# A change to a kernel

A Trainium2 kernel in raw Bass. Each change is traced through the code before it is run; then its result is given, and at the end why.

## The inputs

From the reference program:

~~~python
D_MODEL = 1024
BATCH = 1
SEQ = 128
DEPTH = 2
DEC_BATCH = 1
DEC_SEQ = 256
PAST_LEN = 128
GRID_W = 64
HA = 4
DHA = 64
A_W = HA * 2 * DHA
POOL_WINDOWS = (2, 4, 8, 16)
POOL_G = 4
POOL_GC = 128
POOL_W = POOL_G * POOL_GC
HC = 8
KVC = 2
REPC = HC // KVC
DHC = 64
WINDOW = 128
C_W = HC * DHC
N_BRANCH = 3
BRANCH_W = 512
QBLK = 128
SPLITS = (A_W, A_W, A_W, POOL_W, C_W, KVC * DHC, KVC * DHC)
IN_W = sum(SPLITS)
ROPE_BASE = 10000.0
ROT_HALF = 32
D_FF = 2816
N_EXP = 8
TOP_K = 2
D_FF_E = 1408
N_DENSE = (DEPTH + 1) // 2
N_MOE = DEPTH // 2
EPS = 1e-6
NEG_INF = -1e30
kernel_name = "hybrid_diffusion_prefix_step"
F32 = jnp.float32
_drawn_inputs = setup_inputs
def setup_inputs(seed: int = 0) -> dict:
    key = jax.random.key(seed)
    ks = iter(jax.random.split(key, 40))
    def nrm(shape, scale=1.0):
        return jax.random.normal(next(ks), shape, F32) * scale
    def gain(shape):
        return 1.0 + nrm(shape, 0.05)
    D = D_MODEL
    return {
        "x_prompt": nrm((BATCH, SEQ, D)),
        "x_sample": nrm((DEC_BATCH, DEC_SEQ, D)),
        "cache_diff_k": nrm((DEC_BATCH, DEPTH, PAST_LEN, HA, 2, DHA)),
        "cache_diff_v": nrm((DEC_BATCH, DEPTH, PAST_LEN, HA, 2 * DHA)),
        "cache_win_k": nrm((DEC_BATCH, DEPTH, PAST_LEN, KVC, DHC)),
        "cache_win_v": nrm((DEC_BATCH, DEPTH, PAST_LEN, KVC, DHC)),
        "c": nrm((DEC_BATCH, D)),
        "c_ctx": nrm((D,)),
        "w_ada": nrm((DEPTH, D, 6 * D), 0.5 * D ** -0.5),
        "b_ada": nrm((DEPTH, 6 * D), 0.01),
        "norm1_g": gain((DEPTH, D)),
        "norm2_g": gain((DEPTH, D)),
        "w_in": nrm((DEPTH, D, IN_W), D ** -0.5),
        "w_gate": nrm((DEPTH, D, N_BRANCH * D), D ** -0.5),
        "lam_p": nrm((DEPTH, 4, DHA), 0.1),
        "subln_g": gain((DEPTH, 2 * DHA)),
        "w_pool": nrm((DEPTH, POOL_G, POOL_GC, POOL_GC), POOL_GC ** -0.5),
        "pool_scale": gain((DEPTH, POOL_W)),
        "sink": nrm((DEPTH, HC), 0.5),
        "w_branch": nrm((DEPTH, N_BRANCH, BRANCH_W, D), BRANCH_W ** -0.5),
        "w_out": nrm((DEPTH, D, D), D ** -0.5),
        "w_ff_gate": nrm((N_DENSE, D, D_FF), D ** -0.5),
        "w_ff_up": nrm((N_DENSE, D, D_FF), D ** -0.5),
        "w_ff_down": nrm((N_DENSE, D_FF, D), D_FF ** -0.5),
        "w_router": nrm((N_MOE, D, N_EXP), D ** -0.5),
        "w_ex_gate": nrm((N_MOE, N_EXP, D, D_FF_E), D ** -0.5),
        "w_ex_up": nrm((N_MOE, N_EXP, D, D_FF_E), D ** -0.5),
        "w_ex_down": nrm((N_MOE, N_EXP, D_FF_E, D), D_FF_E ** -0.5),
        "final_g": gain((D,)),
    }
def setup_inputs(seed=0):
    import zlib
    import numpy as np
    out = dict(_drawn_inputs(seed))
    spreads = {}
    factors = {'cache_win_k': 3.122,
     'cache_win_v': 3.073,
     'b_ada': 2.898,
     'subln_g': 4.454,
     'pool_scale': 4.079,
     'sink': 22.681,
     'norm2_g': 2.674}
    for name, (base, spread) in spreads.items():
        noise = np.random.default_rng([zlib.crc32(name.encode()), seed]).standard_normal(out[name].shape)
        drawn = base * np.exp(spread * noise) if base else spread * noise
        out[name] = __import__('jax').numpy.asarray(drawn.astype(out[name].dtype))
    for name, factor in factors.items():
        out[name] = (out[name] * factor).astype(out[name].dtype)
    return out
~~~

## The kernel

This version passes the check below. Parts that the changes do not touch are left out, as marked.

~~~python
import math
from contextlib import ExitStack
import numpy as np
import concourse.bass as bass
from concourse import mybir
F32 = mybir.dt.float32
F32R = mybir.dt.float32r
ALU = mybir.AluOpType
ACT = mybir.ActivationFunctionType
X = mybir.AxisListType.X
P = 128
D = 1024
KD = D // P
DEPTH = 2
BLK = 3
T = BLK * P
GRID_W = 64
HA, DHA = 4, 64
HC, KVC, DHC = 8, 2, 64
# ... lines 20 to 23 left out
IN_W = 3 * A_COLS + 512 + HC * DHC + 2 * KVC * DHC
# ... lines 25 to 32 left out
N_WIN = IN_W // 256
# ... lines 34 to 39 left out
CHUNKS = (512, 512, 384)
# ... lines 41 to 49 left out
assert ADA_AT[-1] == DEPTH * N_ADA // 2 and ADA_AT[4] % RING == 0 == sum(ADA_SLOTS[4:]) % RING
UNITS_AT = [ADA_AT[4] + N_MIX, ADA_AT[6] + 2 * N_MIX + N_HALF * UNIT]
BASE = (ADA_AT[2], UNITS_AT[0] + N_HALF * UNIT)
EARLY = ADA_SLOTS[0] - RING
ADA_STEPS = {2: tuple(range(10)), 3: tuple(range(10)), 4: (1, 3, 5, 7, 9, 10), 5: (1, 3, 5, 7, 9)}
# ... lines 55 to 64 stand in the diff
    ident = np.eye(P, dtype=np.float32)
    pool = np.zeros((P, 4, T + 2 * P), np.float32)
    def mean_minus_self(n, w):
        m = np.zeros((n, n), np.float32)
        for t in range(n):
            lo, hi = max(t - w // 2, 0), min(t + w - w // 2, n)
            m[lo:hi, t] = np.float32(1.0) / np.float32(hi - lo)
# ... lines 72 to 91 left out
    before = (q[:, None] < q[None, :]).astype(np.float32)
    slots = np.broadcast_to(np.arange(P, dtype=np.float32), (P, P))
# ... lines 94 to 100 left out
def prefix_step_kernel(nc, a, outs, const):
    y_prompt, y_sample, new_dk, new_dv, new_wk, new_wv = outs
    ctx = ExitStack()
    with ctx:
        top = [(nc.sbuf_base + 31) // 32 * 32]
        sb_end = nc.sbuf_base + nc.sbuf_bytes_remaining
        def at(name, cols, offset, dt=F32, shape=None):
            return nc.alloc_sbuf_tensor_at(name, [P] + list(shape or [cols]), dt, offset=offset)
        def place(name, shape, dt=F32):
            n = int(np.prod(shape)) * 4
            t = nc.alloc_sbuf_tensor_at(name, [P] + list(shape), dt, offset=top[0])
            top[0] += (n + 31) // 32 * 32
            return t
        def sem(name):
            return ctx.enter_context(nc.semaphore(name))
# ... lines 116 to 123 left out
        hhi = place("hhi", [KD, T], F32R)
        hlo_at = top[0]
        hlo = place("hlo", [KD, T], F32R)
# ... lines 127 to 130 left out
        oraw_at = top[0]
# ... lines 132 to 167 left out
        vtok = place("vtok", [BLK, 640])
        utok_at = top[0]
        utok = place("utok", [BLK, 512])
        qTA = place("qTA", [4, T])
# ... lines 172 to 178 stand in the diff
        pooled = at("pooled", 4 * T, utok_at, shape=[4, T])
        ebuf = at("ebuf", 4 * T, utok_at, shape=[2, 2, T])
        osq = at("osq", 4 * T, gbuf_at, shape=[4, T])
        ctxk = at("ctxk", 768, gbuf_at, shape=[768])
        kcd = at("kcd", 768, gbuf_at + 3072, shape=[BLK, 256])
        vrows = at("vrows", 2 * P, gbuf_at, shape=[DEPTH, P])
        lamrow = at("lamrow", 512, gbuf_at + 1024, shape=[DEPTH * 2, 2, DHA])
        lamprod = at("lamprod", 256, gbuf_at + 3072, shape=[DEPTH * 2, DHA])
# ... lines 187 to 210 left out
        NQ = MAX_TASKS + 2
        owner = at("owner", NQ * N_EXP, gbuf_at + 1536, shape=[NQ, N_EXP])
        by_task = at("by_task", BLK * NQ * N_EXP, gbuf_at + 1536 + 4 * NQ * N_EXP, shape=[BLK, NQ, N_EXP])
# ... lines 214 to 216 left out
        tk = at("tk", 6 * NQ, tk_at, shape=[6, NQ])
        rowx_at = tk_at + (24 * NQ + 31) // 32 * 32
        rowx = at("rowx", 2 * BLK * N_EXP, rowx_at, shape=[2, BLK, N_EXP])
        assert rowx_at + 8 * BLK * N_EXP <= oraw_at
# ... lines 221 to 227 stand in the diff
        mask = cst[:, C_MASK:C_ROPE].rearrange("p (i k) -> p i k", i=2)
        rope = cst[:, C_ROPE:C_TRI].rearrange("p (b c i) -> p b c i", b=2, c=2)
        tri = cst[:, C_TRI:C_POOL]
        ps = ctx.enter_context(nc.psum_tensor("ps", [P, 8, 512], F32))
# ... lines 232 to 234 left out
        hi_done, lo_done, mm_done = sem("hi_done"), sem("lo_done"), sem("mm_done")
# ... lines 236 to 242 left out
        sil_zeroed, silc_ready, pick_ready = sem("sil_zeroed"), sem("silc_ready"), sem("pick_ready")
        sqs_done, mod_done = sem("sqs_done"), sem("mod_done")
# ... lines 245 to 250 stand in the diff
        s_done, nmax_done, e_done, p_done = sem("s_done"), sem("nmax_done"), sem("e_done"), sem("p_done")
        tp_done, pt_evac, pv_done, o_evac = sem("tp_done"), sem("pt_evac"), sem("pv_done"), sem("o_evac")
# ... lines 253 to 281 left out
        def gate_slot(l, o, half, j):
            return BASE[l] + N_WIN + 6 * o + 3 * half + j + sum(ADA_SLOTS[2 * l + 2:2 * l + 2 + min(o, 2)])
# ... lines 284 to 294 left out
        def win_slot(l, s):
            return BASE[l] + s - (l == 0 and s < 3)
# ... lines 297 to 299 left out
        def ada_raw(n):
            if n < RING or n >= ADA_SLOTS[0]:
                return raw[:, n % RING, :]
            n -= RING
# ... lines 304 to 320 stand in the diff
            else:
                eng.wait_ge(raw_in[n % RING], more + 32 * raw_turn(n))
        block = ctx.enter_context(nc.Block())
        @block.sync
        def _(sp):
            def halves(n, dst, src, axis_cols=None):
                prior = n - RING if n >= ADA_SLOTS[0] + RING else n % RING if n >= ADA_SLOTS[0] else -1
                if prior in of_ada:
                    sp.wait_ge(mm_done, prior + 1)
                elif prior >= 0:
                    sp.wait_ge(lo_done, split_count(prior + 1))
                for i in range(2):
                    sp.dma_start(dst[i], src[i]).then_inc(early_in[n - RING] if RING <= n < ADA_SLOTS[0] else
                                                          raw_in[n % RING], 16)
            def k_by_cols(n, w, k, c0, width):
# ... lines 336 to 341 stand in the diff
                    d = raw[:, j, :].rearrange("p (w k c) -> p w k c", w=2, k=KD)
# ... lines 343 to 349 left out
                for dst, src in pieces:
                    sp.dma_start(dst, src).then_inc(raw_in[j], 16)
            def modulation(phase):
                for i in range(ADA_SLOTS[phase]):
                    l, c = divmod(ADA_AT[phase] + i, N_ADA // 2)
                    k_by_cols(ada_slot(phase, i), a["w_ada"][l], KD, 256 * c, 256)
# ... lines 356 to 359 left out
            for l in range(DEPTH):
# ... lines 361 to 367 stand in the diff
                    for half in range(2):
                        for j in range(2):
                            k_by_cols(gate_slot(l, o, half, j), a["w_gate"][l], KD,
                                      br * D + 512 * half + 256 * j, 256)
                        k_by_cols(branch_slot(l, o, half), a["w_branch"][l, br], 4, 512 * half, 512)
                for j in range(4):
                    k_by_cols(out_slot(l, j), a["w_out"][l], KD, 256 * j, 256)
                if l == 0:
                    n0 = UNITS_AT[l]
                    with sp.Fori(0, N_HALF) as u:
# ... lines 378 to 380 left out
                        for s in range(UNIT):
                            sp.wait_ge(lo_done, u * UNIT + split_count(n0 + s - RING + 1))
# ... lines 383 to 388 left out
            def expert_slot(w, s):
                j = s % MRAW
                if s < E_GU:
                    c, which, kh = s // 4, s % 4 // 2, s % 2
                    d = mraw[j][:, 0:E_USED[s]].rearrange("p (k c) -> p k c", k=4)
                    src = w[which][:, 4 * kh:4 * kh + 4, 512 * c:512 * c + CHUNKS[c]]
                else:
# ... lines 396 to 399 left out
                    src = w[2][:, f[0]:f[-1] + 1, :]
                sp.dma_start(d, src).then_inc(mraw_in[j], 16)
            for s in range(MRAW):
                if s < RING:
                    sp.wait_ge(lo_done, split_count(n0 + s - RING + 1))
                if s == RING:
                    sp.wait_ge(o_ready, 3 * DEPTH)
# ... lines 407 to 409 left out
            with sp.Fori(0, last) as q:
                w, after = [expert(sp.value_load(tasks[0:1, bass.ds(i, 1)], min_val=0, max_val=N_EXP - 1))
                            for i in (q, q + 1)]
                for s in range(MRAW, E_UNIT + MRAW):
                    sp.wait_ge(lo_done, q * E_UNIT + split_count(n0 + s - MRAW + 1))
                    expert_slot(w if s < E_UNIT else after, s % E_UNIT)
            w = expert(sp.value_load(tasks[0:1, bass.ds(last, 1)], min_val=0, max_val=N_EXP - 1))
            for s in range(MRAW, E_UNIT):
                sp.wait_ge(lo_done, last * E_UNIT + split_count(n0 + s - MRAW + 1))
# ... lines 419 to 494 left out
        def _(pe):
            def mm3(out, s, m, first, last, **kw):
                pe.matmul(out, s[0], m[0], start=first, stop=False, **kw)
                pe.matmul(out, s[0], m[1], start=False, stop=False, **kw)
                return pe.matmul(out, s[1], m[0], start=False, stop=last, **kw)
            def slot(n, k):
                return [w[:, n % RING, :].rearrange("p (k c) -> p k c", k=k) for w in (whi, wlo)]
            def ada_product(phase, i):
# ... lines 503 to 509 left out
                mm.then_inc(mm_done, 1)
            def ada_end(phase):
                n = 2 * ADA_SLOTS[phase]
                pe.wait_ge(ada_row, phase + 1)
                for c in range(2):
                    mm = pe.matmul(ps[:, 7, 256 + 32 * c:256 + 32 * c + n], adarow[:, c * P:(c + 1) * P], pick[:, 0:n],
                                   start=True, stop=True)
                mm.then_inc(ada_turned, 1)
# ... lines 518 to 538 left out
            def residual_turned(b):
                if b == 0:
                    pe.wait_ge(res_done, 16)
                for k in range(KD):
                    mm = pe.transpose(ps[:, 2 * b + k // 4, (k % 4) * P:(k % 4 + 1) * P],
# ... lines 544 to 594 stand in the diff
                pe.wait_ge(poolm_in, 16 * (l + 1))
                pe.wait_ge(tr_evac, N_TR * (l + 1))
                for g in range(4):
                    u = [utok[:, b, g * P:(g + 1) * P] for b in range(BLK)]
# ... lines 599 to 683 left out
            def wide(l, n, w, x):
# ... lines 685 to 698 left out
                mm.then_inc(mm_done, 1)
            def branch(l, o):
                for half in range(2):
                    i = 6 * l + 2 * o + half
                    for j in range(2):
                        n = gate_slot(l, o, half, j)
                        pe.wait_ge(lo_done, split_count(n + 1))
# ... lines 706 to 712 stand in the diff
                    n = branch_slot(l, o, half)
                    pe.wait_ge(lo_done, split_count(n + 1))
# ... lines 715 to 719 left out
                    w = slot(n, 4)
# ... lines 721 to 728 left out
                    mm.then_inc(mm_done, 1)
            def out_projection(l):
# ... lines 731 to 733 left out
                for half in range(2):
                    pe.wait_ge(merged_ready, 2 * l + half + 1)
                    for n in first:
                        if half == 0:
                            pe.wait_ge(lo_done, split_count(n + 1))
                        w = slot(n, KD)
                        for j in range(2):
# ... lines 741 to 743 left out
                            if half:
                                mm.then_inc((half_done, mm_done)[j], 1)
                for j in range(2, 4):
                    n = out_slot(l, j)
                    if l == 1 and j == 2:
                        pe.wait_ge(merge_done, 6 * DEPTH)
# ... lines 750 to 752 left out
                    pe.wait_ge(lo_done, split_count(n + 1))
# ... lines 754 to 931 left out
        def _(act):
            copy = ACT.Copy
            def hi(n):
                if n in of_ada:
                    return
                raw_wait(act, n)
                if n >= RING:
                    act.wait_ge(mm_done, n - RING + 1)
                act.activation(whi[:, n % RING, :], raw[:, n % RING, :], copy).then_inc(hi_done, 1)
            def ada_rows(phase):
                act.wait_ge(mm_done, ada_slot(phase, ADA_SLOTS[phase] - 1) + 1)
                act.activation(adarow[:, :], ps[:, 7, 0:256], copy).then_inc(ada_row, 1)
            def ada_end(phase):
                a0, a1 = ADA_AT[phase], ADA_AT[phase + 1]
                dst = turned[:, :, :, :].rearrange("p l n v -> p (l n v)")[:, 4 * a0:4 * a1]
                act.wait_ge(ada_turned, phase + 1)
                act.activation(dst.rearrange("p (i c v) -> p c i v", c=2, v=2),
                               ps[:, 7, 256:320].rearrange("p (c i v) -> p c i v", c=2, v=2)[:, :, 0:a1 - a0, :], copy
                               ).then_inc(ada_read, 1)
            def square(m0, m1):
                act.activation(macc[:, m0:m1, :], xT[:, m0:m1, :], ACT.Square).then_inc(sq_done, 1)
            def root(i):
                act.wait_ge(ssq_done, i + 1)
                act.activation(rcol[:, 0, :], ps[:, 4:4 + BLK, 0], ACT.Sqrt, scale=1.0 / D, bias=epsc[:, 0:1]).then_inc(rms_done, 1)
            def residual_turned(b):
                act.wait_ge(x2_tr, b + 1)
                act.activation(xtok2[:, b, :], ps[:, 2 * b:2 * b + 2, :].rearrange("p a c -> p (a c)"), copy).then_inc(x2_ev, 1)
            def modulate(i):
                l, which = i // 2, i % 2
                sh = (SH1, SH2)[which]
                for p in range(4):
# ... lines 963 to 967 left out
                    for v, t in ((0, slice(P, T)), (1, slice(0, P))):
                        act.activation(macc[:, k, t], macc[:, k, t], ACT.Identity,
                                       scale=amul[:, l, which, k, v:v + 1],
# ... lines 971 to 973 left out
                    if i < 3:
# ... lines 975 to 1011 stand in the diff
                    act.activation(kTA[:, 2 * ti - 4:2 * ti - 2, 0:T], src, copy).then_inc(tr_evac, 1)
                elif ti < 6:
                    act.activation(qTC[:, 2 * ti - 8:2 * ti - 6, :], src, copy, scale=DHC ** -0.5).then_inc(tr_evac, 1)
# ... lines 1015 to 1022 stand in the diff
                act.activation(pooled[:, :, :], ps[:, 4:8, 0:T], copy).then_inc(pool_ev, 1)
            def pool_out(l):
                act.wait_ge(pooly_mm, l + 1)
                for g in range(4):
                    x = act.activation(oraw[:, g, :], ps[:, 4 + g, 0:T], copy, scale=cols[:, l, R_PS + g:R_PS + g + 1])
                    x.then_inc(chain_p, 1)
                act.wait_ge(chain_p, 4 * (l + 1))
                act.activation(ohi[:, :, :], oraw[:, :, :], copy).then_inc(oh_done, 1)
            def attention(l, kind):
# ... lines 1032 to 1043 left out
                def pt_copy(i):
# ... lines 1045 to 1049 left out
                    act.activation(pt[:, n % 2, 0:nk], ps[:, 4 + n % 2, 0:nk], copy).then_inc(pt_evac, 1)
                def o_copy(h):
# ... lines 1052 to 1058 stand in the diff
                exps(0)
                for t in range(12):
                    if t + 1 < 12:
                        exps(t + 1)
                    if t >= 10 and kind == 0:
                        hi(gate_slot(l, kind + 1, 0, t - 10))
# ... lines 1065 to 1075 left out
                if kind == 0:
                    act.activation(osq[:, :, :], oraw[:, :, :], ACT.Square).then_inc(osq_done, 1)
                    act.wait_ge(oss_done, l + 1)
                    act.activation(osq[:, 3, :], ps[:, 4, 0:T], ACT.Sqrt, scale=1.0 / P, bias=epsc[:, 0:1]).then_inc(orms_done, 1)
                else:
                    o_high(l, kind)
            def o_high(l, kind):
                if kind == 0:
                    act.wait_ge(on_done, l + 1)
                act.wait_ge(mm_done, branch_slot(l, kind, 1) + 1)
                act.activation(ohi[:, :, :], oraw[:, :, :], copy).then_inc(oh_done, 1)
            def gate_out(l, o, half, j):
                n = gate_slot(l, o, half, j)
                act.wait_ge(mm_done, n + 1)
# ... lines 1090 to 1092 left out
                act.activation(gbuf[:, 2 * j:2 * j + 2, :], pair(gate_pair(l, n)), ACT.Tanh, scale=0.5).then_inc(gate_evac, 1)
            def units():
                n0 = UNITS_AT[0]
                with act.Fori(0, N_HALF) as u:
                    def unit_hi(s):
                        act.wait_ge(raw_in[s % RING], u * (32 * UNIT // RING) + 32 * raw_turn(n0 + s))
                        act.wait_ge(mm_done, u * UNIT + (n0 + s - RING + 1))
                        used = len(DOWN[s - GU]) * D if GU <= s < UNIT else SLOT
                        act.activation(whi[:, s % RING, 0:used], raw[:, s % RING, 0:used], copy).then_inc(hi_done, 1)
                    for s in range(UNIT):
                        unit_hi(s + 2)
                        if s < GU:
                            act.wait_ge(mm_done, u * UNIT + (n0 + s + 1))
# ... lines 1106 to 1122 left out
            def expert_task(q, more):
# ... lines 1124 to 1141 left out
                act.activation(ysb[:, 0:512], ps[:, 4, :], copy).then_inc(ya_ev, 1)
            def experts():
                act.activation(fin[:, 1, 0:1], epsc[:, :], copy).then_inc(ya_ev, 1)
# ... lines 1145 to 1160 left out
            for r, src in ((R_BADA, a["b_ada"]), (R_N1, a["norm1_g"]), (R_N2, a["norm2_g"]), (R_PS, a["pool_scale"]),
                           (R_SUB, a["subln_g"])):
                n = src.shape[1] // P
                act.dma_start(vrows[r:r + n, :, :], src.rearrange("l (r c) -> r l c", c=P)).then_inc(init_in, 16)
            for r, src in ((R_C, a["c"][0]), (R_CTX, a["c_ctx"]), (R_FIN, a["final_g"])):
                n = src.shape[0] // P
                act.dma_start(vrows[r:r + n, 0, :], src.rearrange("(r c) -> r c", c=P)).then_inc(init_in, 16)
# ... lines 1168 to 1174 left out
            act.activation(cols[:, 0, :], ps[:, 6, 0:R_END], copy).then_inc(v_ev, 1)
            act.activation(cols[:, 1, 0:R_C], ps[:, 6, P:P + R_C], copy).then_inc(v_ev, 1)
# ... lines 1177 to 1182 left out
            for b in range(BLK):
                act.wait_ge(x_tr, b + 1)
                act.activation(xT[:, :, b * P:(b + 1) * P],
                               ps[:, 2 * b:2 * b + 2, :].rearrange("p a (k t) -> p (a k) t", t=P), copy).then_inc(x_ev, 1)
# ... lines 1187 to 1191 left out
            ada_end(0)
            hi(win_slot(0, 0))
            act.wait_ge(mods_ready, 1)
            for l in range(DEPTH):
                b0 = BASE[l]
# ... lines 1197 to 1214 stand in the diff
                    if o:
                        attention(l, o - 1)
                    for half in range(2):
                        for j in range(2):
                            n = gate_slot(l, o, half, j)
                            hi(n + 2)
# ... lines 1221 to 1226 left out
                for half in range(2):
                    k = slice(4 * half, 4 * half + 4)
                    act.wait_ge(mm_done, gate_slot(l, 2, 1, 1) + 1)
                    act.wait_ge(merge_done, 6 * l + 5 + half)
                    act.activation(hhi[:, k, :], macc[:, k, :], copy, scale=0.5).then_inc(mh_done, 1)
                for j in range(4):
                    if l == 1 and j == 2:
                        act.wait_ge(g2_tr, 1)
                        act.activation(adarow[0:KD, :], ps[0:KD, 7, 0:2 * P], copy).then_inc(g2_ready, 1)
# ... lines 1236 to 1249 left out
                else:
                    act.wait_ge(rt_rows, 1)
                    act.activation(lrow[:, :], ps[:, 7, 0:T], copy).then_inc(lrow_ready, 1)
                    for b in range(BLK):
                        act.wait_ge(h2_tr, b + 1)
                        act.activation(h2tok[:, b, :], ps[:, 2 * b:2 * b + 2, :].rearrange("p a c -> p (a c)"), copy
                                       ).then_inc(h2_ev, 1)
# ... lines 1257 to 1263 stand in the diff
            def link(ins):
                count[0] += 1
                ins.then_inc(chain_v, 1)
                dve.wait_ge(chain_v, count[0])
            def lo(n):
                if n in of_ada:
                    return
                dve.wait_ge(hi_done, split_count(n + 1))
                dve.tensor_tensor(wlo[:, n % RING, :], raw[:, n % RING, :], whi[:, n % RING, :].bitcast(F32),
                                  ALU.subtract).then_inc(lo_done, 1)
# ... lines 1274 to 1295 left out
            def h_low(i, p):
                k = slice(2 * p, 2 * p + 2)
                dve.wait_ge(hf_done, 4 * i + p + 1)
                dve.tensor_tensor(hlo[:, k, :], macc[:, k, :], hhi[:, k, :].bitcast(F32), ALU.subtract).then_inc(h_ready, 1)
# ... lines 1300 to 1310 left out
            def modulations(l, c0, c1, norms, read):
                dve.wait_ge(ada_read, read)
                b = cols[:, l, R_BADA + c0:R_BADA + c1].unsqueeze(2).to_broadcast([P, c1 - c0, 2])
                m = mods[:, l, c0:c1]
                link(dve.tensor_tensor(m, turned[:, l, c0:c1, :], b, ALU.add))
# ... lines 1316 to 1318 left out
                    link(dve.tensor_tensor(amul[:, l, which], amul[:, l, which],
                                           cols[:, l, g:g + KD].unsqueeze(2).to_broadcast([P, KD, 2]), ALU.mult))
# ... lines 1321 to 1331 stand in the diff
                              for i in range(2))
                    a1, a2 = x[:, :, :, 0, :], x[:, :, :, 1, :]
                    dve.tensor_tensor(t1, a2, si, ALU.mult)
                    link(dve.tensor_tensor(t2, a1, si, ALU.mult))
                    dve.tensor_tensor(a1, a1, co, ALU.mult)
# ... lines 1337 to 1349 stand in the diff
                            if g == 1 and i == 1:
                                x.then_inc(rope_done, 1)
# ... lines 1352 to 1399 left out
            def merge(l, o, half):
                dve.wait_ge(mm_done, branch_slot(l, o, half) + 1)
                dve.wait_ge(gate_evac, 12 * l + 4 * o + 2 * half + 2)
                dst = macc[:, 4 * half:4 * half + 4, :]
                if o == 0:
                    dve.scalar_tensor_tensor(dst, gbuf[:, :, :], 1.0, ps[:, 4:8, 0:T], ALU.add, ALU.mult).then_inc(merge_done, 1)
# ... lines 1406 to 1426 left out
            def router():
# ... lines 1428 to 1459 left out
                index = slotc[:, P:P + NQ].unsqueeze(2).to_broadcast([P, NQ, 8])
# ... lines 1461 to 1576 left out
            def units():
                n0 = UNITS_AT[0]
                with dve.Fori(0, N_HALF) as u:
# ... lines 1580 to 1595 left out
                    for m in range(KD):
                        if m < KD - 1:
                            dve.wait_ge(down_m, u * (KD - 1) + (m + 1))
                        else:
                            dve.wait_ge(mm_done, u * UNIT + (n0 + UNIT))
# ... lines 1601 to 1613 left out
            dve.memset(rope_t[:, :, :], 0.0).then_inc(unit_done, 8)
# ... lines 1615 to 1619 left out
            dve.tensor_reduce(pick[:, :], ident.rearrange("p (j v) -> p v j", v=32), X, ALU.add).then_inc(pick_ready, 1)
# ... lines 1621 to 1628 left out
            dve.wait_ge(lam_done, DEPTH)
# ... lines 1630 to 1636 left out
            lo(win_slot(0, 0))
            for l in range(DEPTH):
                b0 = BASE[l]
# ... lines 1640 to 1649 stand in the diff
                    if o == 2:
                        o_low(l, o)
                    for half in range(2):
                        for j in range(2):
                            lo(gate_slot(l, o, half, j) + 2)
# ... lines 1655 to 1690 left out
def kernel(**inputs):
# ... lines 1692 to 1702 left out
    outs = [nc.dram_tensor(f"out_{i}_dram", s, F32, kind="ExternalOutput").ap() for i, s in enumerate(_OUTS)]
# ... lines 1704 to 1706 left out
~~~

## The check

Each version is built for the chip and then run in the instruction-level simulator with its race detector on. The run must end, and the outputs must be finite and agree with the reference within bounds. A version can fail by a data race, a semaphore race, a deadlock, NaN or inf, wrong values, a read of memory that it has not written, or a refusal by the build. The simulator fills memory that was never written with NaN and refuses most reads of bytes that still belong to an earlier tile.

## Change 1, to the kernel above

~~~diff
--- before.py
+++ after.py
@@ -55,10 +55,12 @@
 assert all(2 + len(ADA_STEPS[p]) == ADA_SLOTS[p] <= 16 for p in ADA_STEPS)
 SQS = (1, 2, 2 + N_HALF, 3 + N_HALF)
 SQ0 = (0, 5, 5 + 5 * N_HALF, 10 + 5 * N_HALF)
-WIN = (0, 1, 2, 3, 8, 9, 10, 4, 5, 6, 7)
-N_ROT = 7
-WIN_INC = N_WIN + 1
-N_TR = N_ROT + 1
+PROJ = ((0, 512), (512, 512), (2048, 512), (2560, 256), (1024, 512), (1536, 512))
+Q_A, K_A, Q_C, KV_C, V_A, U_B = range(len(PROJ))
+PROJ_SLOTS = ((0, 1), (2, 3), (4, 5), (6,), (7, 8), (9, 10))
+N_ROT = 4
+WIN_INC = 3 * len(PROJ) - 1
+N_TR = 8
 R_BADA, R_N1, R_N2, R_PS, R_SUB, R_C, R_CTX, R_FIN, R_END = 0, 48, 56, 64, 68, 69, 77, 85, 93
 SH1, SC1, G1, SH2, SC2, G2 = (8 * i for i in range(6))
 def shape_constants():
@@ -172,7 +174,7 @@
         kTA = place("kTA", [4, 512])
         qTC = place("qTC", [4, T])
         kTC = place("kTC", [2, 512])
-        stage = place("stage", [2, BLK, 256])
+        stage = place("stage", [BLK, 512])
         ctxv = place("ctxv", [640])
         assert top[0] <= sb_end, (top[0], sb_end)
         pt = at("pt", 2 * T, stage_off := top[0] - 2560 - 2 * BLK * 256 * 4, shape=[2, T])
@@ -221,7 +223,7 @@
         assert 5632 + 8 * KF * P <= 3 * 4 * 4 * T and 4 * SLOT * (MRAW - RING) + 12 * D <= top[0] - shared
         ssum = at("ssum", 2 * T, olo_at, shape=[2, T])
         rcmp = at("rcmp", 2 * BLK * 64, gbuf_at, shape=[2, BLK, 64])
-        rope_t = at("rope_t", 256, oraw_at, shape=[2, 128])
+        rope_t = at("rope_t", 512, oraw_at, shape=[2, 256])
         assert top[0] <= sb_end, (top[0], sb_end)
         assert shared + 2 * KF * T * 4 + 6144 <= sb_end
         ident = cst[:, 0:P]
@@ -245,6 +247,7 @@
         sq_done, ssq_done, xn_done, hf_done = sem("sq_done"), sem("ssq_done"), sem("xn_done"), sem("hf_done")
         h_ready = sem("h_ready")
         win_evac, rope_done, tr_done, tr_evac = sem("win_evac"), sem("rope_done"), sem("tr_done"), sem("tr_evac")
+        proj_block = sem("proj_block")
         layer_in = [sem(f"layer_in{l}") for l in range(DEPTH)]
         poolm_in, kv_out = sem("poolm_in"), sem("kv_out")
         pool_mm, pool_ev, pooly_mm = sem("pool_mm"), sem("pool_ev"), sem("pooly_mm")
@@ -304,17 +307,18 @@
             return early_hi[:, n, :] if n < RING else early_lo[:, n - RING, :]
         def split_count(n):
             return n - sum(x < n for x in of_ada)
-        def win_turn(l, i):
-            return WIN_INC * l + i + 1 + (i >= 6)
+        def evac_turn(l, u, b):
+            return WIN_INC * l + 3 * u + b + 1 - (u > KV_C)
+        def block_turn(l, u, b):
+            return 2 * (len(PROJ) - 1) * l + 2 * (u - (u > KV_C)) + b + 1
         def gate_pair(l, n):
-            return (n - gate_slot(l, 0, 0, 0) + 1) % 2
-        def win_out(s, b=None):
-            if s < 2:
-                out = ps[:, 3 * s:3 * s + 3, 0:256]
-            else:
-                out = ps[:, 2 * (s % 2):2 * (s % 2) + 2, :].rearrange("p a c -> p (a c)")[:, 0:BLK * 256].rearrange(
-                    "p (b c) -> p b c", b=BLK)
-            return out if b is None else out[:, b, :]
+            return (n - gate_slot(l, 0, 0, 0)) % 2
+        def proj_out(u):
+            return ps[:, 3 * (u % 2):3 * (u % 2) + 3, 0:PROJ[u][1]]
+        def turned_banks(ti):
+            if ti % 2 == 0:
+                return (0, 1) if ti in (0, 4) else (3, 4)
+            return (2, 6) if ti in (1, 5) else (5, 6)
         def raw_wait(eng, n, more=0):
             if RING <= n < ADA_SLOTS[0]:
                 eng.wait_ge(early_in[n - RING], 32)
@@ -336,6 +340,13 @@
                 d = ada_raw(n)[:, 0:k * width].rearrange("p (k c) -> p k c", k=k)
                 s = w.rearrange("(k p) c -> p k c", p=P)[:, :, c0:c0 + width]
                 halves(n, [d[:, 0:k // 2], d[:, k // 2:k]], [s[:, 0:k // 2], s[:, k // 2:k]])
+            def projection_slot(l, s):
+                u = [s in x for x in PROJ_SLOTS].index(True)
+                c0, width = PROJ[u]
+                if u == KV_C:
+                    k_by_cols(win_slot(l, s), a["w_in"][l], KD, c0, width)
+                else:
+                    k_by_cols(win_slot(l, s), a["w_in"][l, 512 * PROJ_SLOTS[u].index(s):][0:512], 4, c0, width)
             def unit_slot(w, s):
                 j = s % RING
                 if s < GU:
@@ -361,7 +372,7 @@
                 for s in range(N_WIN):
                     if l == 0 and s == 3:
                         modulation(1)
-                    k_by_cols(win_slot(l, s), a["w_in"][l], KD, 256 * WIN[s], 256)
+                    projection_slot(l, s)
                 for o, br in enumerate(ORDER):
                     if o:
                         modulation(2 * l + o + 1)
@@ -544,51 +555,62 @@
                                       xT[:, k, b * P:(b + 1) * P], ident)
                 mm.then_inc(x2_tr, 1)
             def rot_transposes(l, ti):
-                r = N_TR * l + ti
-                pe.wait_ge(rope_done, N_ROT * l + ti + 1)
-                if r >= 1:
-                    pe.wait_ge(tr_evac, r)
-                for c in range(2):
+                pe.wait_ge(rope_done, N_ROT * l + ti // 2 + 1)
+                if ti % 2 and (l or ti > 1):
+                    pe.wait_ge(tr_evac, N_TR * l + ti - 1)
+                for c, bank in enumerate(turned_banks(ti)):
                     for b in range(BLK):
-                        src = kcd[:, b, c * P:(c + 1) * P] if ti == 6 else stage[:, ti % 2, b, c * P:(c + 1) * P]
-                        mm = pe.transpose(ps[:, 4 + c, b * P:(b + 1) * P], src, ident)
+                        x = 256 * (ti % 2) + c * P
+                        src = kcd[:, b, c * P:(c + 1) * P] if ti == 6 else stage[:, b, x:x + P]
+                        mm = pe.transpose(ps[:, bank, b * P:(b + 1) * P], src, ident)
                 mm.then_inc(tr_done, 1)
             def input_projection(l):
-                def window(s, ks):
-                    n = win_slot(l, s)
-                    w = slot(n, KD)
-                    for b in range(BLK):
-                        for k in ks:
-                            mm = mm3(win_out(s, b), [h[:, k, b * P:(b + 1) * P] for h in (hhi, hlo)],
-                                     [x[:, k, :] for x in w], k == 0, k == KD - 1)
-                    if KD - 1 in ks:
-                        mm.then_inc(mm_done, 1)
+                def products(u, b, ks):
+                    s = PROJ_SLOTS[u][ks[0] // 4 if len(PROJ_SLOTS[u]) == 2 else 0]
+                    w = slot(win_slot(l, s), 4 if len(PROJ_SLOTS[u]) == 2 else KD)
+                    for k in ks:
+                        kw = k % 4 if len(PROJ_SLOTS[u]) == 2 else k
+                        mm = mm3(proj_out(u)[:, b, :], [h[:, k, b * P:(b + 1) * P] for h in (hhi, hlo)],
+                                 [x[:, kw, :] for x in w], k == 0, k == KD - 1)
+                    return mm
                 for p in range(4):
                     pe.wait_ge(h_ready, 8 * l + p + 1)
-                    for s in range(2):
-                        if p == 0:
-                            pe.wait_ge(lo_done, split_count(win_slot(l, s) + 1))
-                        window(s, (2 * p, 2 * p + 1))
-                for s in range(2, N_WIN):
-                    pe.wait_ge(lo_done, split_count(win_slot(l, s) + 1))
-                    pe.wait_ge(win_evac, win_turn(l, s - 2))
-                    window(s, range(KD))
-                    if s == 2:
-                        pe.wait_ge(win_evac, WIN_INC * l + 2)
-                        rot_transposes(l, 0)
-                        if l == 0:
+                    if p % 2 == 0:
+                        pe.wait_ge(lo_done, split_count(win_slot(l, p // 2) + 1))
+                    for b in range(BLK):
+                        mm = products(Q_A, b, (2 * p, 2 * p + 1))
+                        if p == 3 and b < 2:
+                            mm.then_inc(proj_block, 1)
+                    if p % 2:
+                        mm.then_inc(mm_done, 1)
+                for u in range(1, len(PROJ)):
+                    if u > 1:
+                        pe.wait_ge(win_evac, evac_turn(l, u - 2, 2) if u - 2 != KV_C else evac_turn(l, KV_C, 1))
+                        pe.wait_ge(tr_evac, N_TR * l + (2 * (u - 1) if u < U_B else N_TR))
+                    for i, s in enumerate(PROJ_SLOTS[u]):
+                        pe.wait_ge(lo_done, split_count(win_slot(l, s) + 1))
+                        for b in range(BLK):
+                            mm = products(u, b, range(4 * i, 4 * i + 4) if u != KV_C else range(KD))
+                            if b == BLK - 1:
+                                mm.then_inc(mm_done, 1)
+                            elif i == 1:
+                                mm.then_inc(proj_block, 1)
+                            if i == 0 and b and u <= V_A:
+                                ti = 2 * (u - 1) + b - 1
+                                if ti < N_TR - 1:
+                                    rot_transposes(l, ti)
+                                else:
+                                    context_transposes(l)
+                        if l == 0 and s == 2:
                             ada_product(1, 0)
-                    if s == 3 and l == 0:
-                        ada_end(1)
-                    if s <= N_ROT:
-                        rot_transposes(l, s - 1)
-                    if s == N_ROT + 2:
-                        context_transposes(l)
+                        if l == 0 and s == 3:
+                            ada_end(1)
             def context_transposes(l):
                 pe.wait_ge(layer_in[l], 16 * 8)
-                pe.wait_ge(tr_evac, N_TR * l + 7)
+                pe.wait_ge(tr_evac, N_TR * l + 6)
                 for c in range(6):
-                    mm = pe.transpose(ps[:, 4 + c // 4, (c % 4) * P:(c % 4 + 1) * P], ctxk[:, c * P:(c + 1) * P], ident)
+                    mm = pe.transpose(ps[:, turned_banks(7)[c // 4], (c % 4) * P:(c % 4 + 1) * P],
+                                      ctxk[:, c * P:(c + 1) * P], ident)
                 mm.then_inc(tr_done, 1)
             def pool_sums(l):
                 pe.wait_ge(win_evac, WIN_INC * (l + 1))
@@ -706,7 +728,7 @@
                         if i and j == 0:
                             pe.wait_ge(gate_evac, 2 * i)
                         if o == half == 0:
-                            pe.wait_ge(win_evac, win_turn(l, 9 + j))
+                            pe.wait_ge(win_evac, evac_turn(l, V_A, 2) if j == 0 else evac_turn(l, U_B, 0))
                         if o and half == 0 and j == 0:
                             pe.wait_ge(e_done, 24 * l + 12 * o)
                         wide(l, n, slot(n, KD), (hhi, hlo))
@@ -975,37 +997,39 @@
                         act.activation(hhi[:, k:k + 2, :], macc[:, k:k + 2, :], copy).then_inc(hf_done, 1)
                     if i == p == 0:
                         hi(win_slot(0, 1))
-            def input_evac(l, i):
-                act.wait_ge(mm_done, win_slot(l, i) + 1)
-                src, s = win_out(i), WIN[i]
-                if i < N_ROT:
-                    if i >= 2:
-                        act.wait_ge(tr_done, N_TR * l + i - 1)
-                    if i == 4:
-                        act.wait_ge(kv_out, 16 * (6 * l + 2))
-                    if i == 0 and l:
-                        act.wait_ge(kv_out, 16 * 6 * l)
-                    act.activation(stage[:, i % 2], src, copy).then_inc(win_evac, 1)
-                    if s == 10:
-                        act.activation(vtok[:, :, 512:640], src[:, :, P:256], copy).then_inc(win_evac, 1)
-                elif s < 6:
-                    act.activation(vtok[:, :, (s - 4) * 256:(s - 3) * 256], src, copy).then_inc(win_evac, 1)
-                else:
-                    act.activation(utok[:, :, (s - 6) * 256:(s - 5) * 256], src, copy).then_inc(win_evac, 1)
-                if s in (2, 3, 4, 5, 10):
-                    act.wait_ge(win_evac, win_turn(l, i))
-                if s in (2, 3):
-                    act.dma_start(new_dk[0, l].rearrange("t h m d -> t (h m d)")[:, (s - 2) * 256:(s - 1) * 256],
-                                  stage[:, i % 2, 0, :]).then_inc(kv_out, 16)
-                if s in (4, 5):
-                    act.dma_start(new_dv[0, l].rearrange("t h e -> t (h e)")[:, (s - 4) * 256:(s - 3) * 256],
-                                  vtok[:, 0, (s - 4) * 256:(s - 3) * 256]).then_inc(kv_out, 16)
-                if s == 10:
-                    act.dma_start(new_wk[0, l].rearrange("t g d -> t (g d)"), stage[:, 0, 0, 0:P]).then_inc(kv_out, 16)
+            def input_evac(l, u):
+                out = proj_out(u)
+                if u <= KV_C and u:
+                    act.wait_ge(tr_done, N_TR * l + 2 * u)
+                if u == Q_A and l:
+                    act.wait_ge(kv_out, 16 * 4 * l)
+                if u == Q_C:
+                    act.wait_ge(kv_out, 16 * (4 * l + 1))
+                for b in range(BLK):
+                    if u == KV_C or b == BLK - 1:
+                        act.wait_ge(mm_done, win_slot(l, PROJ_SLOTS[u][-1]) + 1)
+                    else:
+                        act.wait_ge(proj_block, block_turn(l, u, b))
+                    if u == KV_C:
+                        act.activation(stage[:, :, 0:P], out[:, :, 0:P], copy).then_inc(win_evac, 1)
+                        act.activation(vtok[:, :, 512:640], out[:, :, P:256], copy).then_inc(win_evac, 1)
+                        break
+                    dst = vtok[:, b, 0:512] if u == V_A else utok[:, b, :] if u == U_B else stage[:, b, :]
+                    act.activation(dst, out[:, b, :], copy).then_inc(win_evac, 1)
+                if u == K_A:
+                    act.wait_ge(win_evac, evac_turn(l, K_A, 0))
+                    act.dma_start(new_dk[0, l].rearrange("t h m d -> t (h m d)"), stage[:, 0, :]).then_inc(kv_out, 16)
+                if u == KV_C:
+                    act.wait_ge(win_evac, evac_turn(l, KV_C, 1))
+                    act.dma_start(new_wk[0, l].rearrange("t g d -> t (g d)"), stage[:, 0, 0:P]).then_inc(kv_out, 16)
                     act.dma_start(new_wv[0, l].rearrange("t g d -> t (g d)"), vtok[:, 0, 512:640]).then_inc(kv_out, 16)
+                if u == V_A:
+                    act.wait_ge(win_evac, evac_turn(l, V_A, 0))
+                    act.dma_start(new_dv[0, l].rearrange("t h e -> t (h e)"), vtok[:, 0, 0:512]).then_inc(kv_out, 16)
             def turned_evac(l, ti):
                 act.wait_ge(tr_done, N_TR * l + ti + 1)
-                src = ps[:, 4:6, 0:T]
+                b0, b1 = turned_banks(ti)
+                src = ps[:, b0:b1 + 1:b1 - b0, 0:T]
                 if ti < 2:
                     act.activation(qTA[:, 2 * ti:2 * ti + 2, :], src, copy, scale=DHA ** -0.5).then_inc(tr_evac, 1)
                 elif ti < 4:
@@ -1015,8 +1039,8 @@
                 elif ti == 6:
                     act.activation(kTC[:, :, 0:T], src, copy).then_inc(tr_evac, 1)
                 else:
-                    act.activation(kTA[:, :, T:512], ps[:, 4, :].rearrange("p (h c) -> p h c", h=4), copy)
-                    act.activation(kTC[:, :, T:512], ps[:, 5, 0:256].rearrange("p (h c) -> p h c", h=2),
+                    act.activation(kTA[:, :, T:512], ps[:, b0, :].rearrange("p (h c) -> p h c", h=4), copy)
+                    act.activation(kTC[:, :, T:512], ps[:, b1, 0:256].rearrange("p (h c) -> p h c", h=2),
                                    copy).then_inc(tr_evac, 1)
             def pool_copy(l):
                 act.wait_ge(pool_mm, l + 1)
@@ -1052,7 +1076,7 @@
                     act.wait_ge(pv_done, it0 + 3 * per * (h + 1))
                     act.activation(oraw[:, h, :], ps[:, 6, 0:T], copy).then_inc(o_evac, 1)
                 if kind == 0:
-                    act.wait_ge(kv_out, 16 * 6 * (l + 1))
+                    act.wait_ge(kv_out, 16 * 4 * (l + 1))
                     act.wait_ge(o_ready, 3 * l + 1)
                 else:
                     act.wait_ge(o_ready, 3 * l + 2)
@@ -1197,18 +1221,23 @@
                 if l:
                     root(2 * l)
                 modulate(2 * l)
-                for s in range(N_WIN):
-                    hi(win_slot(l, s + 2))
-                    input_evac(l, s)
-                    if s == 2:
-                        turned_evac(l, 0)
-                    if 2 <= s <= N_ROT:
-                        turned_evac(l, s - 1)
-                    if s == N_ROT + 2:
-                        turned_evac(l, 7)
-                    if l == 0 and s == 2:
+                for u, slots in enumerate(PROJ_SLOTS):
+                    late = l == 0 and u == K_A
+                    if not late:
+                        hi(win_slot(l, slots[0] + 2))
+                    if 1 <= u <= V_A:
+                        for ti in (2 * u - 2, 2 * u - 1):
+                            turned_evac(l, ti)
+                    if late:
+                        hi(win_slot(l, slots[0] + 2))
                         ada_rows(1)
-                    if l == 0 and s == 3:
+                    if l == 0 and u == Q_A:
+                        input_evac(l, u)
+                    if len(slots) == 2:
+                        hi(win_slot(l, slots[1] + 2))
+                    if l or u:
+                        input_evac(l, u)
+                    if late:
                         ada_end(1)
                 pool_copy(l)
                 for o in range(3):
@@ -1257,7 +1286,7 @@
                     act.wait_ge(h2_ev, BLK)
                     act.dma_start(h2d.rearrange("(b p) d -> p b d", p=P), h2tok[:, :, :]).then_inc(h2_out, 16)
                     experts()
-            act.wait_ge(kv_out, 16 * 6 * DEPTH)
+            act.wait_ge(kv_out, 16 * 4 * DEPTH)
         @block.vector
         def _(dve):
             count = [0]
@@ -1321,11 +1350,11 @@
                 if 0 in norms:
                     lam_init = 0.8 - 0.6 * math.exp(-0.3 * l)
                     link(dve.tensor_scalar(subg[:, l:l + 1], cols[:, l, R_SUB:R_SUB + 1], 1.0 - lam_init, None, ALU.mult))
-            def rotate(l, ti):
-                dve.wait_ge(win_evac, win_turn(l, ti))
-                heads = 2 if ti == 6 else 4
+            def rotate(l, u):
+                heads = 2 if u == KV_C else 8
                 for b in range(2):
-                    x = stage[:, ti % 2, b + 1, 0:heads * 64].rearrange("p (h s f i) -> p h s f i", h=heads, s=2, f=2)
+                    dve.wait_ge(win_evac, evac_turn(l, u, 0 if u == KV_C else b + 1))
+                    x = stage[:, b + 1, 0:heads * 64].rearrange("p (h s f i) -> p h s f i", h=heads, s=2, f=2)
                     co, si = (rope[:, b, c, :].rearrange("p (s i) -> p s i", s=2).unsqueeze(1)
                               .to_broadcast([P, heads, 2, 16]) for c in range(2))
                     t1, t2 = (rope_t[:, i, 0:heads * 32].rearrange("p (h s i) -> p h s i", h=heads, s=2)
@@ -1337,13 +1366,13 @@
                     link(dve.tensor_tensor(a2, a2, co, ALU.mult))
                     dve.tensor_tensor(a1, a1, t1, ALU.subtract)
                     x = dve.tensor_tensor(a2, a2, t2, ALU.add)
-                    if b == 0 or ti == 6:
+                    if b == 0 or u == KV_C:
                         link(x)
                     else:
                         x.then_inc(rope_done, 1)
-                        dve.wait_ge(rope_done, N_ROT * l + ti + 1)
-                if ti == 6:
-                    src = stage[:, ti % 2, :, 0:P]
+                        dve.wait_ge(rope_done, N_ROT * l + u + 1)
+                if u == KV_C:
+                    src = stage[:, :, 0:P]
                     for g in range(2):
                         for i in range(2):
                             x = dve.tensor_copy(kcd[:, :, g * P + i * 64:g * P + i * 64 + 64], src[:, :, g * 64:g * 64 + 64])
@@ -1640,10 +1669,14 @@
                 if l:
                     reciprocal_root(2 * l)
                 normalise(2 * l, l > 0)
-                for s in range(N_WIN):
-                    lo(win_slot(l, s + 2))
-                    if s < N_ROT:
-                        rotate(l, s)
+                for u, slots in enumerate(PROJ_SLOTS):
+                    lo(win_slot(l, slots[0] + 2))
+                    if l == 0 and u == Q_A:
+                        rotate(l, u)
+                    if len(slots) == 2:
+                        lo(win_slot(l, slots[1] + 2))
+                    if u < N_ROT and (l or u):
+                        rotate(l, u)
                 for o in range(3):
                     if o:
                         attention(l, o - 1)
~~~

### Trace

**Step 1. The hunks in order.**
- Constants: `WIN` becomes `PROJ`/`PROJ_SLOTS`; `N_ROT` 7→4, `WIN_INC` 12→17; `N_TR` stays 8.
- `stage` becomes [3,512]; `rope_t` becomes [2,256] at `oraw_at`; semaphore `proj_block` is new.
- Helpers: `evac_turn`, `block_turn`, `proj_out` (banks 0-2 or 3-5), `turned_banks`; `gate_pair` flips parity.
- Sync: `projection_slot` loads four k rows by 512 columns, except KV_C.
- PE: `rot_transposes`, `input_projection` and `context_transposes` are rewritten; the first gates wait on new counts.
- ACT: `input_evac`, `turned_evac`, the loop and the `kv_out` counts (6→4 per layer).
- DVE: `rotate` per projection; the loop is reordered.

**Step 2. Weights and slots.** Does each slot hold what PE reads? The columns are qA 0, kA 512, vA 1024, u 1536, qC 2048, kvC 2560, which sum to 2816 = 11·256. For slot 3, `PROJ_SLOTS[1].index(3)` is 1, so rows 512..1023 and columns 512..1023 load. `d` is 4·512 = 2048 columns, the same extent as 8·256. PE for u=1, i=1 takes k=4..7 and `kw = k % 4` = 0..3. Q_A takes slot 0 for p=0,1 and slot 1 for p=2,3. KV_C has one slot, k=0..7, `kw = k`. The contents agree. Each output is at most 512 fp32, one bank.

**Step 3. Counts.** `win_evac` gets 3,3,3,2,3,3 = 17, which is `3*6-1`. `evac_turn(0,3,1)`=11, `evac_turn(0,4,0)`=12, `evac_turn(0,5,2)`=17. `proj_block` gets two from Q_A (`p == 3 and b < 2`) and two each from u=1,2,4,5 (i==1), none from KV_C: 10 per layer. `block_turn(0,4,0)`=7 follows 6 from u=0..2, and `block_turn(1,0,0)`=11. `rope_done` gets 1 each for u=0..3, the last from the `kcd` copy, matching `N_ROT`=4. `mm_done` gets one per slot, and the ada slot's increment falls between slots 2 and 3, where SP also loads it.

**Step 4. PSUM banks.** Do transposes hit an open group?
- u=1 accumulates in 3-5; ti 0,1 use (0,1),(2,6).
- u=2 accumulates in 0-2; ti 2,3 use (3,4),(5,6).
- u=3 accumulates in 3-5; ti 4,5 use (0,1),(2,6).
- u=4 accumulates in 0-2; ti 6,7 use (3,4),(5,6).

None shares a bank, so no `first_mm` clear (the Trainium skill's PSUM page: it clears the whole bank in the written quadrants) reaches an open sum. Old data: ti=0 waits `rope_done` 1, behind DVE's wait on `win_evac` 3, so banks 0-2 are already read. ti=2 likewise has 6, ti=4 has 9, ti=6 has 11. Bank 6: ti=3 waits `tr_evac` 2, ti=5 waits 4, context waits 6. Layer 1 ti=1 waits 8. Layer 0 ti=1 has no such wait, but ACT's reads of bank 6, into `cols` and in `root`, precede the `win_evac` increments behind `rope_done`, and DVE's in `scaled` precede `rope_done` itself.

**Step 5. Reuse by the next projection.** u=2 waits `win_evac` 3 and `tr_evac` 2; u=3 waits 6 and 4; u=4 waits 9 and 6; u=5 waits 11 and 8. Each covers both users of its banks. ACT reads bank b after `proj_block` while PE writes bank b+1, which is a different bank. u=1 has no evacuation wait: `root` reads banks 4-6 before `modulate`, which `h_ready` follows, so banks 4 and 5 are ordered. Bank 3's earlier user, the `x_tr` copies on ACT, is also before it.

**Step 6. The single `stage`.** Can K_A overwrite Q_A early? `input_evac` waits `tr_done` 2u: 2, 4, 6, after both transposes of the earlier contents, themselves after the rotation. DVE rotates block 1 after the evacuation of block 1, while ACT writes block 2: disjoint. The new_dk DMA reads block 0, never rotated. Q_C waits `kv_out` 16·(4l+1), and only that DMA is then in flight, since layer 1's Q_A waits 64. The other three are covered by 16·4·(l+1) before attention writes `pt`. `stage` is still 6144 bytes, so `pt`'s offset arithmetic is unchanged.

**Step 7. Deadlock, layer 0.** Let W = BASE[0]; slots 0,1,2 are W-1, W, W+1, ada is W+2, slot 3 is W+3. `RING`'s definition is left out; try 3.
- ACT: `hi(2)`, evacuate Q_A, `hi(3)` needing `mm_done` W+1, given by Q_A.
- DVE: `lo(2)`, `rotate(0,0)`, `lo(3)`. PE's slot 2 needs only `lo(2)`; ti 0 needs the rotation.
- ACT reads ti 0,1, then `hi(4)` needs W+2, given at slot 2's b=2 before ti=1. `ada_rows(1)` waits W+3, from `ada_product`.
- `hi(5)` also needs W+3. PE's slot 3 has `lo(3)`. ACT evacuates K_A; PE's `ada_end(1)` already has its row.

Middle, u=2: `hi(6)` needs W+4 (slot 3); PE has `lo(4)`, ti=2 needs `rope_done` 2; `hi(7)` needs W+5 (slot 4), posted before ti=3. u=3: `hi(8)` needs slot 5. Last, u=5: `hi(11)` needs slot 8, `hi(12)` needs slot 9, whose `lo(9)` came at u=4. The gates continue with `hi(n+2)`, slot 13. No cycle; a larger ring only relaxes these waits.

**Step 8. Deadlock, layer 1.** ACT issues `hi(2)`, `hi(3)` (needs slot 0 done), then evacuates. DVE does both `lo` before rotating. PE's Q_A needs neither. At u=1, `hi(4)` needs slot 1, and `hi(5)` after ti 1 needs slot 2. Progress holds.

**Step 9. Operands.** `ps[:, 2:7:4, 0:T]` gives banks 2 and 6 through a later dimension, within the same partition, legal for ACT. `5:7:1` gives 5 and 6. Context puts c 0-3 in bank 5 and 4-5 in bank 6, matching `b0`, `b1`. Rotation views are [128,8,2,16], with `rope_t` using 256 columns per half. `rope_t` grows to 2048 bytes inside the 6144 of `oraw`; `pool_out` writes `oraw` only after every rotation. Other aliases of that range are in omitted lines.

**Step 10. Gates.** For j=0 the pair index is 0, for j=1 it is 1. If `pair` is two adjacent banks, gate 0 needs V_A read (`evac_turn(V_A,2)`) and gate 1 needs banks 2,3, the latter by `evac_turn(U_B,0)`. By gate 1 the pool sums had already waited for all 17. Offsets 0,1,3,4 give 0,1,1,0, and the half-1 start waits `gate_evac` 2. The flip makes the last gate before attention use pair 0 rather than pair 1; the score waits are in omitted lines, so this stays unsettled.

**Step 11. Weighing.** No printed line yields a fault. The riskiest new access is the transpose into banks 2 and 6 amid open accumulation; `pe.wait_ge(rope_done, ...)` with `pe.wait_ge(tr_evac, N_TR * l + ti - 1)` closes it. The residual risk is a bank race between the flipped gate pair and the unseen attention scores, then an unseen alias of the larger `rope_t`. The forecast is a pass.

Verdict before the run: it passes the check (chance of passing: 80 in 100).

### Result

The version failed with a data race.

~~~text
PsumBankConflict: PSUM bank conflict (core 0): PE WRITE(ps) and the earlier Activation READ(ps) both use PSUM bank 3, partitions 0-31, and nothing orders them: the earlier instruction is Activation instruction #66 and engine PE is only synchronized with Activation instructions through #65.
Prior Instruction I-7437 : ACT Activation out=[dt.float32@vtok_93_set+512:[[1920, 128], [640, 3], [1, 128]]] in=[dt.float32@ps_set+1664:[[4096, 128], [512, 3], [1, 128]], 0, 1, 0] func=ActivationFunctionType.Copy  update:S[win_evac]++1
Current Instruction I-1609 :  PE Matmult wait:S[rope_done]>=4 out=[dt.float32@ps_set+1536:[[4096, 128], [1, 128]]] in=[dt.float32@cst_64_set:[[576, 128], [1, 128]], dt.float32@kcd_106_set:[[768, 128], [1, 128]]] start_tensor_calc=True stop_tensor_calc=True is_transpose=True tile_size=(128, 128) tile_position=(0, 0) 
~~~

## Trying a fix

The current instruction is PE's first transpose of ti=6: it reads `kcd`, writes `ps+1536` (bank 3, column 0) and waits `rope_done` >= 4. The prior one is Activation #66, the `vtok[:, :, 512:640]` copy in the KV_C branch of `input_evac`; `ps+1664` is column 128 of bank 3. That branch increments `win_evac` to 10 with the `stage` copy (#65) and to 11 with this copy. `rotate` waits only for `evac_turn(l, u, 0 if u == KV_C else b + 1)`, which is 10, so `rope_done` 4 does not cover #66; step 4 counted 11. Moving ti=6 to bank 3 by `turned_banks` exposed that wait. The repair must order both copies before the transpose. Waiting for 11 in `rotate` does so through `rope_done`. The other rotations already wait for their third copy.

~~~diff
--- before.py
+++ after.py
@@ -1354,5 +1354,5 @@
                 heads = 2 if u == KV_C else 8
                 for b in range(2):
-                    dve.wait_ge(win_evac, evac_turn(l, u, 0 if u == KV_C else b + 1))
+                    dve.wait_ge(win_evac, evac_turn(l, u, 1 if u == KV_C else b + 1))
                     x = stage[:, b + 1, 0:heads * 64].rearrange("p (h s f i) -> p h s f i", h=heads, s=2, f=2)
                     co, si = (rope[:, b, c, :].rearrange("p (s i) -> p s i", s=2).unsqueeze(1)
~~~

The wait becomes 11 in layer 0 and 28 in layer 1, so `rope_done` 4 and 8 follow both KV_C copies and banks 3 to 5 are read before ti=6 and the context transposes write. ACT issues the two copies with no wait between them, so no cycle arises and no count changes. The remaining risk is a later race that this one hid, likely at the flipped gate pairs against the unseen attention scores. Chance of passing: 80 in 100.

The patched version passed the check.

The run confirms that, with the wait at 11, the check finds no race in either layer; the patched version was not run on a chip. The patch cures the fault. It gives up the overlap of the KV_C rotation with the `vtok` copy; a wait on PE before ti=6 would keep it. The try says that moving ti=6 to bank 3 by `turned_banks` "exposed that wait", which is not the whole of it. The change itself lowered the wait, from `win_turn(l, 6)`, which covered both copies, and `proj_out` moved the KV_C products into banks 3 to 5. Had ti=6 stayed in banks 4 and 5, it would still have written banks that the `vtok` copy reads.

## Why change 1 failed

The Trainium skill's PSUM page gives the rule: accesses by two engines to one bank and quadrant must be ordered, whatever columns they touch. Before the change two things protected these lines. `rotate` waited for `win_turn(l, 6)`, 8 in layer 0, which counts both KV_C copies, and the transposes wrote banks 4 and 5, while that window lay in banks 0 and 1.

On a chip an overlap raises `PSUM_COLLISION` and spoils the read. The DVE rotation in between makes that overlap improbable, but nothing excludes it; not run.

The trace in hindsight. Step 4 went wrong: "ti=2 likewise has 6, ti=4 has 9, ti=6 has 11." The first two values hold, because there `rotate` waits for the projection's last evacuation, but the third does not: the printed line gives 10 for u=3. Step 3 had already counted two increments for KV_C, and `input_evac` prints the second one on a copy that reads `out[:, :, P:256]`, so the gap of one could be seen before the run.

Step 11 carried the error into its conclusion: "No printed line yields a fault" is false. What it said of the waits for banks 2 and 6 holds for ti=5 and, in layer 1, for ti=1, while in layer 0 ti=1 has the `rope_done` wait alone; but the fault was an unfinished read in bank 3. The 11 in step 5 is right, but it guards u=5, which comes after ti=6. The doubt in step 10 about the gate pairs is not what the message reports, and the patched version passed with the flipped pairs as they were.

To carry over. When a PSUM bank is reused behind a wait on another engine's result, compute the exact semaphore value that engine waited for and compare it with the turn of the last access to the bank by any other engine. Take special care where one stage posts several increments and the waiter needs only the first for its own data.
